# A change to a kernel

A Trainium2 kernel in Tile for eight cores. Each change is traced through the code before it is run; then its result is given, and at the end why.

## The inputs

From the reference program:

~~~python
D_MODEL = 1024
BATCH = 1
SEQ = 512
DEPTH = 2
CHUNK = 64
N_B_LAYERS = DEPTH // 2
N_A_LAYERS = DEPTH - N_B_LAYERS
SSM_EXPAND = 2
SSM_D_INNER = SSM_EXPAND * D_MODEL
SSM_HEAD_DIM = 64
SSM_HEADS = SSM_D_INNER // SSM_HEAD_DIM
SSM_GROUPS = 8
SSM_HEADS_PER_GROUP = SSM_HEADS // SSM_GROUPS
SSM_STATE = 128
SSM_CONV = 4
SSM_CONV_DIM = SSM_D_INNER + 2 * SSM_GROUPS * SSM_STATE
SSM_IN_DIM = 2 * SSM_D_INNER + 2 * SSM_GROUPS * SSM_STATE + SSM_HEADS
SSD_CHUNK = CHUNK
DT_MIN = 0.001
DT_MAX = 0.1
DIFF_HEAD_DIM = 64
DIFF_V_DIM = 2 * DIFF_HEAD_DIM
DIFF_HEADS = D_MODEL // DIFF_V_DIM
DIFF_WIDTH = DIFF_HEADS * DIFF_V_DIM
KV_DIM = DIFF_HEADS * 2 * DIFF_HEAD_DIM + DIFF_WIDTH
Q_BLOCK = 128
ALIBI_MAX_EXP = 8.0
EPS = 1e-5
kernel_name = "yoco_mamba2_diffattn_alibi_trunk"
_drawn_inputs = setup_float32
def setup_float32(seed: int = 0) -> dict:
    key = jax.random.key(0)
    ks = jax.random.split(key, 18)
    f32 = jnp.float32
    def nrm(k, shape, scale):
        return jax.random.normal(k, shape, f32) * scale
    def gain(k, shape):
        return 1.0 + 0.05 * jax.random.normal(k, shape, f32)
    x = jax.random.normal(ks[0], (BATCH, SEQ, D_MODEL), f32)
    a_norm_g = gain(ks[1], (N_A_LAYERS, D_MODEL))
    a_w_in = nrm(ks[2], (N_A_LAYERS, D_MODEL, SSM_IN_DIM), D_MODEL ** -0.5)
    a_conv_w = nrm(ks[3], (N_A_LAYERS, SSM_CONV, SSM_CONV_DIM), SSM_CONV ** -0.5)
    a_conv_b = nrm(ks[4], (N_A_LAYERS, SSM_CONV_DIM), 0.01)
    u = jax.random.uniform(ks[5], (N_A_LAYERS, SSM_HEADS), f32)
    dt0 = jnp.exp(u * (math.log(DT_MAX) - math.log(DT_MIN)) + math.log(DT_MIN))
    a_dt_bias = dt0 + jnp.log(-jnp.expm1(-dt0))
    a_a_log = jnp.log(jax.random.uniform(ks[6], (N_A_LAYERS, SSM_HEADS), f32, 1.0, 16.0))
    a_d_skip = gain(ks[7], (N_A_LAYERS, SSM_HEADS))
    a_gate_norm_g = gain(ks[8], (N_A_LAYERS, SSM_D_INNER))
    a_w_out = nrm(ks[9], (N_A_LAYERS, SSM_D_INNER, D_MODEL), SSM_D_INNER ** -0.5)
    kv_norm_g = gain(ks[10], (D_MODEL,))
    w_kv = nrm(ks[11], (D_MODEL, KV_DIM), D_MODEL ** -0.5)
    b_norm_g = gain(ks[12], (N_B_LAYERS, D_MODEL))
    b_w_in = nrm(ks[13], (N_B_LAYERS, D_MODEL, 2 * DIFF_WIDTH), D_MODEL ** -0.5)
    b_lambda = nrm(ks[14], (N_B_LAYERS, 4, DIFF_HEAD_DIM), 0.1)
    b_sub_g = gain(ks[15], (N_B_LAYERS, DIFF_V_DIM))
    b_w_out = nrm(ks[16], (N_B_LAYERS, DIFF_WIDTH, D_MODEL), DIFF_WIDTH ** -0.5)
    final_norm_g = gain(ks[17], (D_MODEL,))
    return {"x": x, "a_norm_g": a_norm_g, "a_w_in": a_w_in, "a_conv_w": a_conv_w,
            "a_conv_b": a_conv_b, "a_dt_bias": a_dt_bias, "a_a_log": a_a_log,
            "a_d_skip": a_d_skip, "a_gate_norm_g": a_gate_norm_g, "a_w_out": a_w_out,
            "kv_norm_g": kv_norm_g, "w_kv": w_kv, "b_norm_g": b_norm_g, "b_w_in": b_w_in,
            "b_lambda": b_lambda, "b_sub_g": b_sub_g, "b_w_out": b_w_out,
            "final_norm_g": final_norm_g}
def setup_float32(seed=0):
    import zlib
    import numpy as np
    out = dict(_drawn_inputs(seed))
    spreads = {}
    factors = {'a_conv_b': 5.005, 'kv_norm_g': 3.068, 'b_norm_g': 3.04, 'b_sub_g': 4.391}
    for name, (base, spread) in spreads.items():
        noise = np.random.default_rng([zlib.crc32(name.encode()), seed]).standard_normal(out[name].shape)
        drawn = base * np.exp(spread * noise) if base else spread * noise
        out[name] = __import__('jax').numpy.asarray(drawn.astype(out[name].dtype))
    for name, factor in factors.items():
        out[name] = (out[name] * factor).astype(out[name].dtype)
    return out
def setup_inputs():
    return {k: jnp.asarray(v).astype(jnp.bfloat16) for k, v in setup_float32(0).items()}
~~~

## The kernel

This version passes the check below. Parts that the changes do not touch are left out, as marked.

~~~python
import contextlib
import math
from concourse import mybir
import concourse.bass as bass
from concourse.libnrt import ArmIdentity
from concourse.replica_groups import get_dma_mask_from_physical
BF = mybir.dt.bfloat16
F32 = mybir.dt.float32
HF = mybir.dt.float16
ALU = mybir.AluOpType
AF = mybir.ActivationFunctionType
AX = mybir.AxisListType
GROUPS = [list(range(8))]
EPS = 1e-5
NP = 4
LAMBDA_INIT = 0.8 - 0.6 * math.exp(-0.3)
def input_shard_spec():
    eight = ("core_a", "core_b", "hbm")
    return {
        "a_w_out": (None, None, eight),
        "b_w_out": (None, None, eight),
        "final_norm_g": (eight,),
        "a_gate_norm_g": (None, eight),
        "a_dt_bias": (None, eight),
        "a_a_log": (None, eight),
        "a_d_skip": (None, eight),
    }
ET = mybir.EngineType
U16 = mybir.dt.uint16
def kernel(tc, ins, outs):
    nc = tc.nc
    out = outs[0][0]
    with tc.sbuf_pool(name="c", bufs=1) as cp, tc.sbuf_pool(name="w", bufs=2) as wp, \
            tc.psum_pool(name="ps", bufs=1) as pp:
        body(tc, nc, ins, out, cp, wp, pp)
NEARLY = 4
TANH = set()
AVAIL = dict(xT0=4.05, xT1=6.75, rows0=4.1, rows1=7.6, wx0=4.95, wx1=7.55, wdt=8.35, wb=9.85, rowsb=11.25, cb=11.25, wc=11.25, wz=12.85,
             rows2=12.9, xcol=13.6, wo=16.5, w40=22.0, lam4=22.3, subg=22.5, wob=23.9, fg=24.1)
PRIO = [
# ... lines 41 to 66 left out
FORCE = [
# ... lines 68 to 81 left out
LAT = {"PE": dict(PE=0.0, DVE=.2, ACT=.2, POOL=.2), "ACT": dict(PE=.18, DVE=.05, ACT=.14, POOL=.14),
       "DVE": dict(PE=.15, DVE=.12, ACT=.13, POOL=.16, NET=1.1), "POOL": dict(PE=.12, DVE=.07, ACT=.1, POOL=.1)}
COL = .0656 / 128
PHYS = {a.logical: a.pa for a in (ArmIdentity(k, n=128) for k in range(128))}
class Plan:
    def __init__(self, nbanks):
        self.ops, self.writers, self.avail, self.nbanks = [], {}, {}, nbanks
    def op(self, alts, r, w, al=None, extra=0.0):
        if isinstance(alts, tuple):
            alts = [alts]
        deps = set()
        for k in list(r) + list(w):
            deps.update(self.writers.get(k, ()))
        for k in r:
            assert k in self.writers or k in self.avail, k
        o = dict(alts=alts, deps=sorted(deps), r=r, w=w, al=al, extra=extra, i=len(self.ops),
                 ready=max([self.avail.get(k, 0.0) for k in r] + [0.0]))
        self.ops.append(o)
        for k in w:
            self.writers.setdefault(k, []).append(o["i"])
        return o["i"]
    def lat(self, a, ea, eb):
        return self.ops[a]["extra"] + LAT.get(ea, {}).get(eb, 0.0)
    def schedule(self, free, prio=None, force=None):
        ops = self.ops
        succ = [[] for _ in ops]
        for o in ops:
            for d in o["deps"]:
                succ[d].append(o["i"])
        tail = [0.0] * len(ops)
        for o in reversed(ops):
            e, du, _ = o["alts"][0]
# ... lines 114 to 121 left out
        while left:
            cand = []
            for i in left:
# ... lines 125 to 130 left out
                for e, du, fn in (o["alts"] if not force or force[i] < 0 else o["alts"][force[i]:force[i] + 1]):
# ... lines 132 to 134 left out
                    if best is None or t + du < best[1] - 1e-9:
                        best = (t, t + du, e, fn)
                cand.append((best[1], best, i))
            assert cand, "no bank left"
            _, b0, _ = min(cand, key=lambda c: (c[0], c[2]))
            conf = [c for c in cand if c[1][2] == b0[2] and c[1][0] < b0[1] - 1e-9]
            _, (t, f, e, fn), i = max(conf, key=lambda c: (tail[c[2]], -c[2]))
            o = ops[i]
            bank = None
# ... lines 144 to 150 left out
            for b in owner:
                if i in users[b] and not (users[b] & left):
                    banks[owner[b]] = f
            res.append((t, f, e, fn, i))
        self.owner = owner
        return sorted(res, key=lambda c: (c[0], c[4]))
def body(tc, nc, ins, out, cp, wp, pp):
    V, S, G, T = nc.vector, nc.scalar, nc.gpsimd, nc.tensor
    def const(shape, dt, name):
        return cp.tile(shape, dt, name=name)
    def tmp(shape, dt, name):
        return wp.tile(shape, dt, name=name)
    def ps(shape, dt=F32):
        return pp.tile(shape, dt, name="psb", tag="psb")
# ... lines 165 to 179 left out
    dtb = const([128, 4], BF, "dtb")
    alog = const([128, 4], BF, "alog")
    dsk = const([128, 4], BF, "dsk")
    xcol = const([128, 4, 128], BF, "xcol")
    wo = const([128, 16, 128], BF, "wo")
    w40 = const([128, 8, 4, 128], BF, "w40")
    w4 = const([128, 8, 4, 128], HF, "w4")
    wob = const([128, 8, 128], BF, "wob")
    lam4 = const([128, 4, 64], BF, "lam4")
    fg = const([128, 128], BF, "fg")
    subg = const([128, 128], BF, "subg")
    ld = nc.sync.dma_start
    la = nc.scalar.dma_start
    lg = nc.gpsimd.dma_start
    cw = ins["a_conv_w"][0]
    cb = ins["a_conv_b"]
    xT = [const([128, 8, 256], BF, f"xT{a}") for a in range(2)]
    nc.sync.dma_start_transpose(out=xT[0][:], in_=x[0:256, :])
    pid = nc.sync.partition_id()
    nc.sync.dma_start_transpose(out=xT[1][:], in_=x[256:512, :])
    la(out=rows0[:], in_=ins["a_norm_g"][0].rearrange("(k p) -> k p", p=128))
    pida = nc.scalar.partition_id()
    la(out=wx[:, 0:4, :], in_=win[:, 0:4, bass.ds(pida * 256 + 2048, 256)])
    la(out=wx[:, 4:8, :], in_=win[:, 4:8, bass.ds(pida * 256 + 2048, 256)])
    la(out=rows1[0:8, :], in_=cw[:, bass.ds(pida * 256, 256)].rearrange("k (b c) -> b k c", b=2))
    la(out=rows1[8:16, :], in_=cw.rearrange("k (s c) -> s k c", c=1024)[2:4, :, bass.ds(pida * 128, 128)])
    ld(out=wdt[:], in_=win[:, :, bass.ds(pid * 4 + 6144, 4)])
    ld(out=wb[:], in_=win[:, :, bass.ds(pid * 128 + 4096, 128)])
    ld(out=wc[:], in_=win[:, :, bass.ds(pid * 128 + 5120, 128)])
    ld(out=rowsb[0:2, :], in_=cb[0, bass.ds(pid * 256, 256)].rearrange("(b c) -> b c", b=2))
    ld(out=rowsb[2:4, :], in_=cb[0].rearrange("(s c) -> s c", c=1024)[2:4, bass.ds(pid * 128, 128)])
    if TANH:
        ld(out=cbrow[0:1, 0:2, :], in_=cb[:, bass.ds(pid * 256, 256)])
        ld(out=cbrow[0:1, 2:4, :], in_=cb.rearrange("o (s c) -> o s c", c=1024)[:, 2:4, bass.ds(pid * 128, 128)])
    ld(out=wz[:], in_=win[:, :, bass.ds(pid * 256, 256)])
    ld(out=rows2[0:2, :], in_=ins["a_gate_norm_g"][0].rearrange("(k p) -> k p", p=128))
    ld(out=rows2[2:10, :], in_=ins["kv_norm_g"][:].rearrange("(k p) -> k p", p=128))
    ld(out=rows2[10:18, :], in_=ins["b_norm_g"][0].rearrange("(k p) -> k p", p=128))
    ld(out=xcol[:], in_=x.rearrange("(q p) c -> p q c", p=128)[:, :, bass.ds(pid * 128, 128)])
    ld(out=wo[:], in_=ins["a_w_out"][0].rearrange("(k p) c -> p k c", p=128))
    wkv = ins["w_kv"][:, :].rearrange("(k p) c -> p k c", p=128)
    wqg = ins["b_w_in"][0].rearrange("(k p) c -> p k c", p=128)
    ld(out=w40[:, :, 0, :], in_=wqg[:, :, bass.ds(pid * 128, 128)])
    ld(out=w40[:, :, 1, :], in_=wqg[:, :, bass.ds(pid * 128 + 1024, 128)])
    ld(out=w40[:, :, 2, :], in_=wkv[:, :, bass.ds(pid * 128, 128)])
    ld(out=w40[:, :, 3, :], in_=wkv[:, :, bass.ds(pid * 128 + 1024, 128)])
    ld(out=lam4[:], in_=ins["b_lambda"][0].partition_broadcast(128))
    ld(out=subg[:], in_=ins["b_sub_g"][0].partition_broadcast(128))
    ld(out=wob[:], in_=ins["b_w_out"][0].rearrange("(k p) c -> p k c", p=128))
    ld(out=fg[:], in_=ins["final_norm_g"][:].partition_broadcast(128))
    yT = [const([128, 256], HF, f"yT{p}") for p in range(NP - 1)]
    e1 = [const([128, 8, 256], HF, f"e1_{p}") for p in range(NP - 1)]
    yL = [const([128, 128], HF, f"yL{b}") for b in range(2)]
    e1L = [const([128, 8, 128], HF, f"e1L_{b}") for b in range(2)]
    pay2 = [const([128, 130 if p < NP - 1 else 128], U16, f"pay2_{p}") for p in range(NP)]
    e2 = [const([128, 8, 130 if p < NP - 1 else 128], U16, f"e2_{p}") for p in range(NP)]
    pay2s = const([128, 2], U16, "pay2s")
    e2s = const([128, 8, 2], U16, "e2s")
    oT = [const([128, 128], HF, f"oT{p}") for p in range(NP)]
    e3 = [const([128, 8, 128], HF, f"e3_{p}") for p in range(NP)]
    pay4 = [const([128, 130], U16, f"pay4_{p}") for p in range(NP)]
    e4 = [const([128, 8, 130], U16, f"e4_{p}") for p in range(NP)]
    bankt = [pp.tile([128, 512], F32, name=f"bank{i}") for i in range(8)]
    P = Plan(7)
    P.avail.update(AVAIL)
    st = {}
    def bk(n, dt=F32):
        b = bankt[P.owner[n]]
        return b[:] if dt == F32 else b[:].bitcast(dt)
    def pe(n, cols):
        return n * max(.03, cols * COL)
    cc = None
    with contextlib.ExitStack() as stack, tc.manual_schedule(engines={ET.PE, ET.DVE, ET.Activation, ET.Pool}):
        def ag(dst, src, i, dur):
            kd = f"E{i}"
            def send():
                inc = cc.remote_dma_broadcast_einops(dst[:], src[:], remote_sem=cc.sems[i], repeat="R p f -> S p R f")
                cc.wait_inc(cc.sems[i], inc, acquire=[dst[:]])
            P.op(("POOL", .06, send), [f"pay{i}"], [f"trig{i}"], extra=.45)
            P.op(("NET", dur, None), [f"trig{i}"], [kd], extra=1.0)
        def to0(dst, src, i, dur):
            def send():
                for arm in tc.SwitchCoreId([ET.Pool], n=128):
                    r = arm.logical % 8
                    peers = [PHYS[arm.logical - r + j] for j in range(8)]
                    masks = [get_dma_mask_from_physical(q.phys, peers[0].phys) for q in peers]
                    cc.remote_dma(dst[:, r, :], src[:], remote_sem=cc.sems[i], pid=peers[0].pnc, routing_id=peers[0].rid, dma_engine_mask=masks[r])
                    if r == 0:
                        cc.wait_inc(cc.sems[i], sum(bin(m).count("1") for m in masks), acquire=[dst[:]])
            P.op(("POOL", .06, send), [f"pay{i}"], [f"trig{i}"], extra=.45)
            P.op(("NET", dur, None), [f"trig{i}"], [f"E{i}"], extra=1.0)
        ones_bf = const([128, 512], BF, "ones_bf")
        ident = const([128, 128], HF, "ident")
        identb = const([128, 128], BF, "identb")
        tri_le = const([128, 128], HF, "tri_le")
        tri_gt = const([128, 128], HF, "tri_gt")
        negh = const([128, 1], F32, "negh")
        ob = ones_bf[:, 0:128]
        V.memset(ones_bf[:], 1.0)
        V.memset(negh[:], -0.5)
        for p in range(NP):
            V.memset(e4[p][:], 0)
        P.avail.update(ones=1.0, negh=1.0)
        half_bf = const([128, 256], BF, "half_bf")
        P.op(("DVE", .27, lambda: V.memset(half_bf[:], 0.5)), [], ["half"])
        def asel(o, i, cm, step, op, ki, ko):
            P.op(("POOL", .24, lambda: G.affine_select(out=o, in_=i, pattern=[[step, 128]], compare_op=op, fill=0.0, base=0,
                                                       channel_multiplier=cm)), [ki], [ko])
        asel(ident[:], ob, 1, -1, ALU.is_equal, "ones", "ident")
        asel(identb[:], ob, 1, -1, ALU.is_equal, "ones", "identb")
        for k, t, src in (("alog", alog, "a_a_log"), ("dtb", dtb, "a_dt_bias"), ("dsk", dsk, "a_d_skip")):
            P.op(("POOL", .53, lambda t=t, src=src: lg(out=t[:], in_=ins[src][0].partition_broadcast(128))), ["ident"], [k], extra=2.6)
        asel(tri_le[:], ob, -1, 1, ALU.is_ge, "ones", "tri_le")
        asel(tri_gt[:], ob, 1, -1, ALU.is_gt, "ones", "tri_gt")
        alibi = const([128, 512], F32, "alibi")
        slt = const([128, 8], F32, "slt")
        nslope = const([128, 1], F32, "nslope")
        P.op(("POOL", .5, lambda: G.iota(alibi[:], pattern=[[1, 512]], base=-384, channel_multiplier=-1,
                                         allow_small_or_imprecise_dtypes=True)), [], ["iota"])
        def slopes():
            for i in range(8):
                V.memset(slt[:, i:i + 1], 2.0 ** -(i + 1))
            V.tensor_copy(nslope[:], slt[:, bass.ds(pidv, 1)])
        P.op(("DVE", 1.7, slopes), [], ["nslope"])
        P.op(("DVE", .6, lambda: V.scalar_tensor_tensor(alibi[:], alibi[:], -1.0, alibi[:], ALU.mult, ALU.max)), ["iota"], ["al1"])
        def al2():
            V.tensor_scalar(alibi[:], alibi[:], nslope[:], None, ALU.mult)
            V.memset(alibi[0:64, 448:512], 1e9)
        P.op(("DVE", .6, al2), ["al1", "nslope"], ["alibi"])
        uT = const([128, 4, 515], HF, "uT")
        P.op(("DVE", .02, lambda: V.memset(uT[:, :, 0:3], 0.0)), [], ["uT0"])
        def rstd(ss, key, name, scale, eps=EPS):
            ms, r = const([128, 1], F32, "ms" + name), const([128, 1], F32, "rs" + name)
            P.op([("DVE", .07, lambda: V.tensor_scalar(ms[:], ss, scale, eps, ALU.mult, ALU.add)),
                  ("POOL", .15, lambda: G.tensor_scalar(ms[:], ss, scale, eps, ALU.mult, ALU.add))], [key], ["ms" + name])
            P.op(("POOL", .51, lambda: G.tensor_tensor(r[:], ms[:], negh[:], ALU.pow)), ["ms" + name, "negh"], ["rs" + name])
            return r
        eps8, j8 = const([128, 8, 1], F32, "eps8"), const([128, 8, 1], F32, "j8")
        P.op(("DVE", .05, lambda: V.memset(eps8[:], EPS / 8)), [], ["eps8"])
        def rstd8(e, key, ms, name):
            r = const([128, 1], F32, "rs" + name)
            P.op(("DVE", .09, lambda: V.scalar_tensor_tensor(j8[:], e.bitcast(F32), 1.0 / 1024, eps8[:], ALU.mult, ALU.add,
                                                             accum_out=ms[:])), [key, "eps8"], ["ms" + name])
            P.op(("POOL", .51, lambda: G.tensor_tensor(r[:], ms[:], negh[:], ALU.pow)), ["ms" + name, "negh"], ["rs" + name])
            return r
        def scalemul(o, i, sc, n):
            return [("DVE", n[0], lambda: V.tensor_scalar(o, i, sc, None, ALU.mult)),
                    ("ACT", n[1], lambda: S.activation(o, i, AF.Copy, scale=sc))]
        def copy(o, i, nd, na, first="ACT"):
            a = [("ACT", na, lambda: S.copy(o, i)), ("DVE", nd, lambda: V.tensor_copy(o, i))]
            return a if first == "ACT" else a[::-1]
        cols1 = const([128, 28], F32, "cols1")
        diagw = const([128, 16, 128], HF, "diagw")
        hT = [const([128, 8, 256], HF, f"hT{a}") for a in range(2)]
        def hs(p, k):
            return hT[p // 2][:, k, 128 * (p % 2):128 * (p % 2) + 128]
        for n, t, lo, hi in (("0", rows0, 0, 8), ("1", rows1, 8, 24), ("b", rowsb, 24, 28)):
            P.op(("PE", .03, lambda n=n, t=t, m=hi - lo: T.transpose(bk("tpw" + n, BF)[:, 0:m], t[:], identb[0:m, 0:m])),
                 ["rows" + n, "identb"], ["tpw" + n], al="tpw" + n)
            P.op(("DVE", .09, lambda n=n, lo=lo, hi=hi: V.tensor_scalar(
                cols1[:, lo:hi], bk("tpw" + n, BF)[:, 0:hi - lo], 0.5 if n == "1" else 1.0, None, ALU.mult)), ["tpw" + n], ["cols" + n])
        junk = const([128, 512], BF, "junk")
        sqT = [const([128, 8, 256], BF, f"sqT{a}") for a in range(2)]
        rs4, rsh4 = const([128, 4], F32, "rs4"), const([128, 4], F32, "rsh4")
        rb = [const([128, 256], F32, f"rbx{a}") for a in range(2)]
        def norm(a):
            xa = xT[a]
            for i in range(2):
                o_, i_ = sqT[a][:, 4 * i:4 * i + 4, :], xa[:, 4 * i:4 * i + 4, :]
                P.op([("DVE", .56, lambda o_=o_, i_=i_: V.tensor_tensor(o_, i_, i_, ALU.mult)),
                      ("ACT", .95, lambda o_=o_, i_=i_: S.activation(o_, i_, AF.Square))], [f"xT{a}"], [f"sq{a}"])
            for i in range(4):
                def hd(i=i):
                    for k in (2 * i, 2 * i + 1):
                        V.tensor_scalar(hT[a][:, k, :], xa[:, k, :], cols1[:, k:k + 1], None, ALU.mult)
                def ha(i=i):
                    for k in (2 * i, 2 * i + 1):
                        S.activation(hT[a][:, k, :], xa[:, k, :], AF.Copy, scale=cols1[:, k:k + 1])
                def hp(i=i):
                    G.tensor_tensor(hT[a][:, 2 * i:2 * i + 2, :], xa[:, 2 * i:2 * i + 2, :],
                                    cols1[:, 2 * i:2 * i + 2].unsqueeze(2).to_broadcast([128, 2, 256]), ALU.mult)
                P.op([("DVE", .4, hd), ("ACT", .72, ha), ("POOL", 1.0, hp)], [f"xT{a}", "cols0"], [f"h{a}p{i}"])
            n, bn = f"ssx{a}", f"bcx{a}"
            def ssm():
                for q in range(2):
                    for k in range(8):
                        T.matmul(bk(n)[:, q:q + 1], sqT[a][:, k, 128 * q:128 * q + 128], ones_bf[:, 0:1], start=(k == 0), stop=(k == 7))
            P.op(("PE", pe(16, 1), ssm), [f"sq{a}", "ones"], [n], al=n)
            ms = const([128, 2], F32, f"msx{a}")
            r_ = rs4[:, 2 * a:2 * a + 2]
            P.op(("DVE", .07, lambda: V.tensor_scalar(ms[:], bk(n)[:, 0:2], 1.0 / 1024, EPS, ALU.mult, ALU.add)), [n], [f"msx{a}"])
            P.op(("POOL", .67, lambda: G.tensor_tensor(r_, ms[:], negh[:].to_broadcast([128, 2]), ALU.pow)), [f"msx{a}", "negh"], [f"rs{a}"])
            P.op([("POOL", .15, lambda: G.tensor_scalar(rsh4[:, 2 * a:2 * a + 2], r_, 0.5, 0.0, ALU.mult, ALU.add)),
                  ("DVE", .07, lambda: V.tensor_scalar(rsh4[:, 2 * a:2 * a + 2], r_, 0.5, None, ALU.mult))], [f"rs{a}"], [f"rsh{a}x"])
            dr = const([128, 256], HF, f"dr{a}")
            def drd():
                for q in range(2):
                    V.tensor_scalar(dr[:, 128 * q:128 * q + 128], ident[:], rs4[:, 2 * a + q:2 * a + q + 1], None, ALU.mult)
            P.op(("DVE", .32, drd), [f"rs{a}", "ident"], [f"dr{a}"])
            P.op(("PE", pe(1, 256), lambda: T.matmul(bk(bn)[:, 0:256], ob, dr[:], start=True, stop=True)), [f"dr{a}", "ones"], [bn], al=bn)
            P.op([("ACT", .26, lambda: S.copy(rb[a][:], bk(bn)[:, 0:256])), ("DVE", .33, lambda: V.tensor_copy(rb[a][:], bk(bn)[:, 0:256]))],
                 [bn], [f"rb{a}x"])
        for a in range(2):
            norm(a)
        for b in range(4):
            def dwp(b=b):
                G.tensor_tensor(diagw[:, 4 * b:4 * b + 4, :], ident[:].unsqueeze(1).to_broadcast([128, 4, 128]),
                                cols1[:, 8 + 4 * b:12 + 4 * b].unsqueeze(2).to_broadcast([128, 4, 128]), ALU.mult)
            def dwd(b=b):
                for k in range(4):
                    V.tensor_scalar(diagw[:, 4 * b + k, :], ident[:], cols1[:, 8 + 4 * b + k:9 + 4 * b + k], None, ALU.mult)
            def dwa(b=b):
                for k in range(4):
                    S.activation(diagw[:, 4 * b + k, :], ident[:], AF.Copy, scale=cols1[:, 8 + 4 * b + k:9 + 4 * b + k])
            P.op([("POOL", 1.0, dwp), ("DVE", .65, dwd), ("ACT", 1.17, dwa)], ["cols1", "ident"], [f"diagw{b}"])
        nega = const([128, 4], F32, "nega")
        P.op(("ACT", .1, lambda: S.activation(nega[:], alog[:], AF.Exp)), ["alog"], ["nega"])
        dcol = const([128, 2], F32, "dcol")
        diagd = const([128, 2, 128], HF, "diagd")
        dskv = dsk[:].rearrange("p (b t) -> p t b", t=2)
        def dd():
            V.tensor_copy(dcol[0:64, :], dskv[0:64, 0, :])
            V.tensor_copy(dcol[64:128, :], dskv[64:128, 1, :])
            for b in range(2):
                V.tensor_scalar(diagd[:, b, :], ident[:], dcol[:, b:b + 1], None, ALU.mult)
        P.op(("DVE", .6, dd), ["dsk", "ident"], ["diagd"])
        W = [wx[:, :, 0:128], wx[:, :, 128:256], wb, wc]
        xb = [const([128, 4, 256], HF, f"xb{a}") for a in range(2)]
        def uproj(a, g):
            n = f"u{a}{g}"
            w = 2 if g == 0 else 4
            for j in range(8 // w):
                def mm(j=j):
                    for i in range(2):
                        for k in range(w * j, w * j + w):
                            T.matmul(bk(n)[:, 256 * i:256 * i + 256], W[2 * g + i][:, k, :], hT[a][:, k, :], start=(j == 0 and i == 0 and k == 0),
                                     stop=(k == 7), skip_group_check=True)
                P.op(("PE", pe(2 * w, 256), mm), [f"h{a}p{i}" for i in range(w * j // 2, w * j // 2 + w // 2)] + ([f"wx{j // 2}"] if g == 0 else ["wb", "wc"]), [n], al=n if j == 0 else None)
            P.op(("DVE", .6, lambda: V.tensor_tensor(uT[:, 2 * g:2 * g + 2, 3 + 256 * a:259 + 256 * a], bk(n).rearrange("p (a b) -> p a b", a=2),
                                                     rb[a][:].unsqueeze(1).to_broadcast([128, 2, 256]), ALU.mult)), [n, f"rb{a}x"], [f"uT{a}{g}"])
        silus, tanhs = [], []
        def conv(a, g):
            n = f"c{a}{g}"
            def mm():
                for i in range(2):
                    b = 2 * g + i
                    for k in range(4):
                        T.matmul(bk(n)[:, 256 * i:256 * i + 256], diagw[:, b * 4 + k, :], uT[:, b, 256 * a + k:256 * a + k + 256],
                                 start=(k == 0), stop=(k == 3 and a not in TANH))
                    if a in TANH:
                        T.matmul(bk(n)[:, 256 * i:256 * i + 256], cbrow[:, b, :], half_bf[:], start=False, stop=True)
            P.op(("PE", pe(10 if a in TANH else 8, 256), mm), [f"uT{a}{g}", "uT0", f"uT0{g}", f"diagw{2 * g}", f"diagw{2 * g + 1}"]
                 + (["cb", "half"] if a in TANH else []), [n], al=n)
            if a in TANH:
                th = const([128, 512], HF, f"th{a}{g}")
                P.op(("ACT", .48, lambda: S.activation(th[:], bk(n), AF.Tanh)), [n, "tab0"], ["th" + n])
                P.op(("DVE", .6, lambda: V.scalar_tensor_tensor(xb[a][:, 2 * g:2 * g + 2, :], th[:].rearrange("p (a b) -> p a b", a=2), 1.0,
                                                                bk(n).rearrange("p (a b) -> p a b", a=2), ALU.add, ALU.mult)),
                     [n, "th" + n], [f"xb{a}{g}"])
                tanhs.append("th" + n)
                return
            for i in range(2):
                b = 2 * g + i
                P.op(("ACT", .36, lambda i=i, b=b: S.activation(xb[a][:, b, :], bk(n)[:, 256 * i:256 * i + 256], AF.Silu, scale=2.0, bias=cols1[:, 24 + b:25 + b])),
                     [n, "T1", "colsb"], [f"xb{a}{g}"])
            silus.append(f"xb{a}{g}")
        f16_ = [128, 4, 4]
        dtv, av, lnv, dt, adtf, adtr = (const(f16_, F32, n) for n in ("dtv", "av", "lnv", "dt", "adtf", "adtr"))
        adt = const(f16_, HF, "adt")
        e8 = const([128, 2, 4, 4], F32, "e8")
        R = [const([128, 4, 128], HF, f"R{p}") for p in range(NP)]
        def dtmm():
            for p in range(NP):
                for k in range(8):
                    T.matmul(bk("dp")[:, 4 * p:4 * p + 4], hs(p, k), wdt[:, k, :], start=(k == 0), stop=(k == 7))
        P.op(("PE", .85, dtmm), [f"h{a}p{i}" for a in range(2) for i in range(4)] + ["wdt"], ["dp"], al="dp")
        P.op(("DVE", .09, lambda: V.tensor_tensor(dtv[:], bk("dp")[:, 0:16].rearrange("p (a b) -> p a b", a=4),
                                                  rs4[:].unsqueeze(2).to_broadcast(f16_), ALU.mult)), ["dp", "rs0", "rs1"], ["dtv0"])
        P.op(("DVE", .09, lambda: V.tensor_tensor(dtv[:], dtv[:], dtb[:].unsqueeze(1).to_broadcast(f16_), ALU.add)), ["dtv0", "dtb"], ["dtv"])
        P.op(("DVE", .09, lambda: V.scalar_tensor_tensor(av[:], dtv[:], -1.0, dtv[:], ALU.mult, ALU.max)), ["dtv"], ["av"])
        def lns():
            S.activation(av[:], av[:], AF.Exp, scale=-1.0)
            S.activation(lnv[:], av[:], AF.Ln, bias=1.0)
# ... lines 463 to 467 left out
        P.op(("DVE", .09, lambda: V.scalar_tensor_tensor(dt[:], dtv[:], 0.0, lnv[:], ALU.max, ALU.add)), ["dtv", "lnv"], ["dt"])
        P.op(("DVE", .09, lambda: V.scalar_tensor_tensor(adtf[:], dt[:], -1.0, nega[:].unsqueeze(1).to_broadcast(f16_), ALU.mult, ALU.mult)),
             ["dt", "nega"], ["adtf"])
        P.op(("DVE", .08, lambda: V.tensor_copy(adt[:], adtf[:])), ["adtf"], ["adt"])
        P.op(("DVE", .08, lambda: V.tensor_copy(adtr[:], adt[:])), ["adt"], ["adtr"])
        def cums():
            adt2 = adt[:].rearrange("p a b -> p (a b)")
            T.matmul(bk("ap")[:, 0:16], tri_le[:], adt2, start=True, stop=True)
            T.matmul(bk("ap")[:, 16:32], ob, adt2, start=True, stop=True)
        P.op(("PE", .06, cums), ["adt", "tri_le", "ones"], ["ap"], al="ap")
        P.op(("ACT", .08, lambda: S.activation(e8[:].rearrange("p a b c -> p (a b c)"), bk("ap")[:, 0:32], AF.Exp)), ["ap", "tab0"], ["e8"])
        def mkR(p):
            def rp():
                G.tensor_tensor(R[p][:], tri_le[:].unsqueeze(1).to_broadcast([128, 4, 128]),
                                adtr[:, p, :].unsqueeze(2).to_broadcast([128, 4, 128]), ALU.mult)
            def rd():
                for hh in range(4):
                    V.tensor_scalar(R[p][:, hh, :], tri_le[:], adtr[:, p, hh:hh + 1], None, ALU.mult)
            def ra():
                for hh in range(4):
                    S.activation(R[p][:, hh, :], tri_le[:], AF.Copy, scale=adtr[:, p, hh:hh + 1])
            P.op([("POOL", 1.0, rp), ("DVE", .65, rd), ("ACT", 1.17, ra)], ["adtr", "tri_le"], [f"R{p}"])
        for a in range(2):
            for g in range(2):
# ... lines 492 to 495 left out
        def seg(p, tab):
            sg, dec = f"seg{p}", decs[p]
            P.op(("PE", pe(1, 512), lambda: T.matmul(bk(sg), tri_gt[:], R[p][:].rearrange("p a b -> p (a b)"), start=True, stop=True)),
                 [f"R{p}", "tri_gt"], [sg], al=sg)
            P.op(("ACT", .48, lambda: S.activation(dec[:].rearrange("p a b -> p (a b)"), bk(sg), AF.Exp)), [sg, tab], [f"dec{p}"])
# ... lines 501 to 511 left out
        def zproj(p):
            a, zn = p // 2, f"z{p}"
            def zp():
                for k in range(8):
                    T.matmul(bk(zn)[:, 0:256], hs(p, k), wz[:, k, :], start=(k == 0), stop=(k == 7))
            P.op(("PE", pe(8, 256), zp), [f"h{a}p{i}" for i in range(4)] + ["wz"], [zn], al=zn)
            P.op(("ACT", .28, lambda: S.activation(sz[p][:], bk(zn)[:, 0:256], AF.Silu, scale=rs4[:, p:p + 1])), [zn, "T1", f"rs{a}"], [f"sz{p}"])
            silus.append(f"sz{p}")
        for p in range(NP):
            zproj(p)
# ... lines 522 to 526 left out
        P.op(("DVE", .08, lambda: V.tensor_copy(cols2[:], bk("tpc", BF)[:, 0:18])), ["tpc"], ["cols2"])
        Sb = [const([128, 256], HF, f"Sb{p}") for p in range(NP - 1)]
        def v4(ap, n=4):
            return ap.rearrange("p (a b) -> p a b", a=n)
        def ssd(p):
            a = p // 2
            def xbp(b):
                return xb[a][:, b, 128 * (p % 2):128 * (p % 2) + 128]
            dec, M = decs[p], const([128, 4, 128], HF, f"M{p}")
            xdt, cbm = const([128, 4, 64], HF, f"xdt{p}"), const([128, 128], HF, f"cbm{p}")
            tr, cbn, yn_, yopn, stn, zn, tyn = (f"{n}{p}" for n in ("tr", "cbp", "y", "yop", "st", "z", "ty"))
            x0, x1 = f"xb{a}0", f"xb{a}1"
            def trx():
                for b in range(2):
                    T.transpose(bk(tr, HF)[:, b * 128:(b + 1) * 128], xbp(b), ident[:])
            P.op(("PE", pe(2, 128), trx), [x0, "ident"], [tr], al=tr)
            P.op(("DVE", .34, lambda: V.tensor_tensor(xdt[:], v4(bk(tr, HF)[:, 0:256]),
                                                      dt[:, p, :].unsqueeze(2).to_broadcast([128, 4, 64]), ALU.mult)),
                 [tr, "dt"], [f"xdt{p}"])
            def cbt():
                T.matmul(bk(cbn)[:, 0:128], xbp(2), xbp(3), start=True, stop=True)
                if p < NP - 1:
                    T.transpose(bk(cbn, HF)[:, 256:384], xbp(2), ident[:])
            P.op(("PE", pe(2, 128), cbt), [x1, "ident"], [cbn], al=cbn)
            P.op(("DVE", .2, lambda: V.tensor_tensor(cbm[:], bk(cbn)[:, 0:128], tri_le[:], ALU.mult)), [cbn, "tri_le"], [f"cbm{p}"])
            P.op(("DVE", .34, lambda: V.tensor_tensor(M[:], dec[:], cbm[:].unsqueeze(1).to_broadcast([128, 4, 128]), ALU.mult)),
                 [f"cbm{p}", f"dec{p}"], [f"M{p}"])
            if p < NP - 1:
                btok, x2 = const([128, 128], HF, f"btok{p}"), const([128, 4, 64], HF, f"x2_{p}")
                P.op([("ACT", .16, lambda: S.copy(btok[:], bk(cbn, HF)[:, 256:384])),
                      ("DVE", .13, lambda: V.tensor_copy(btok[:], bk(cbn, HF)[:, 256:384]))], [cbn], [f"btok{p}"])
                P.op([("DVE", .34, lambda: V.tensor_tensor(x2[:], xdt[:], dec[:, :, 127:128].to_broadcast([128, 4, 64]), ALU.mult)),
                      ("POOL", .57, lambda: G.tensor_tensor(x2[:], xdt[:], dec[:, :, 127:128].to_broadcast([128, 4, 64]), ALU.mult))],
                     [f"xdt{p}", f"dec{p}"], [f"x2{p}"])
                P.op(("PE", pe(1, 256), lambda: T.matmul(bk(stn)[:, 0:256], btok[:], x2[:].rearrange("p a b -> p (a b)"), start=True, stop=True)),
# ... lines 562 to 564 left out
                          ("DVE", .33, lambda: V.tensor_copy(Sb[0][:], bk(stn)[:, 0:256]))], [stn], ["Sb0"])
                else:
                    sd = const([128, 256], F32, f"sd{p}")
                    P.op([("POOL", .57, lambda: G.tensor_tensor(v4(sd[:]), v4(Sb[p - 1][:]), e8[:, 1, p, :].unsqueeze(2).to_broadcast([128, 4, 64]), ALU.mult)),
                          ("DVE", .34, lambda: V.tensor_tensor(v4(sd[:]), v4(Sb[p - 1][:]), e8[:, 1, p, :].unsqueeze(2).to_broadcast([128, 4, 64]), ALU.mult))],
                         [f"Sb{p - 1}", "e8"], [f"sd{p}"])
                    P.op(("DVE", .34, lambda: V.tensor_tensor(Sb[p][:], sd[:], bk(stn)[:, 0:256], ALU.add)), [f"sd{p}", stn], [f"Sb{p}"])
# ... lines 572 to 575 left out
                P.op(("DVE", .34, lambda: V.tensor_tensor(v4(yo[:]), v4(bk(yopn)[:, 0:256]),
                                                          e8[:, 0, p, :].unsqueeze(2).to_broadcast([128, 4, 64]), ALU.mult)),
                     [yopn, "e8"], [f"yo{p}"])
            def yd():
                y = bk(yn_)
                for b in range(2):
                    T.matmul(y[:, b * 128:(b + 1) * 128], xbp(b), diagd[:, b, :], start=(b == 0), stop=False, skip_group_check=True)
                for hh in range(4):
                    T.matmul(y[:, hh * 64:(hh + 1) * 64], M[:, hh, :], xdt[:, hh, :], start=False,
                             stop=(hh == 3 and p == 0), skip_group_check=True)
                if p > 0:
                    T.matmul(y[:, 0:256], ident[:], yo[:], start=False, stop=True, skip_group_check=True)
# ... lines 588 to 591 left out
            ss = const([128, 1], F32, f"ssg{p}")
            P.op([("POOL", .1, lambda: G.memset(ug[:, 256:257], 16.0 * math.sqrt(EPS))),
                  ("DVE", .05, lambda: V.memset(ug[:, 256:257], 16.0 * math.sqrt(EPS)))], [], [f"uge{p}"])
            P.op(("DVE", .34, lambda: V.tensor_tensor(ug[:, 0:256], bk(yn_)[:, 0:256], sz[p][:], ALU.mult)), [yn_, f"sz{p}"], [f"ug{p}"])
            P.op(("ACT", .4, lambda: S.activation(junk[:, 0:257], ug[:], AF.Square, scale=1.0 / 16, accum_out=ss[:])), [f"ug{p}", f"uge{p}"], [f"ssg{p}"])
            P.op(("POOL", .51, lambda: G.tensor_tensor(r[:], ss[:], negh[:], ALU.pow)), [f"ssg{p}", "negh"], [f"rsg{p}"])
            yn = const([128, 256], HF, f"yn{p}")
            P.op(scalemul(yn[:], ug[:, 0:256], r[:], (.26, .4)), [f"ug{p}", f"rsg{p}"], [f"yn{p}"])
            def ty():
                for b in range(2):
                    T.transpose(bk(tyn, HF)[:, b * 128:(b + 1) * 128], yn[:, b * 128:(b + 1) * 128], ident[:])
            if p < NP - 1:
                P.op(("PE", pe(2, 128), ty), [f"yn{p}", "ident"], [tyn], al=tyn)
                def yta():
                    for b in range(2):
                        S.activation(yT[p][:, 128 * b:128 * b + 128], bk(tyn, HF)[:, 128 * b:128 * b + 128], AF.Copy, scale=cols2[:, b:b + 1])
                P.op([("DVE", .34, lambda: V.tensor_tensor(v4(yT[p][:], 2), v4(bk(tyn, HF)[:, 0:256], 2),
                                                           cols2[:, 0:2].unsqueeze(2).to_broadcast([128, 2, 128]), ALU.mult)),
                      ("ACT", .5, yta)], [tyn, "cols2"], [f"pay{p}"])
                ag(e1[p], yT[p], p, 1.46)
            else:
                for b in range(2):
                    def ty1(b=b):
                        T.transpose(bk(f"{tyn}{b}", HF)[:, 0:128], yn[:, b * 128:(b + 1) * 128], ident[:])
                    k = p if b == 0 else 16
                    P.op(("PE", pe(1, 128), ty1), [f"yn{p}", "ident"], [f"{tyn}{b}"], al=f"{tyn}{b}")
                    P.op([("DVE", .16, lambda b=b: V.tensor_scalar(yL[b][:], bk(f"{tyn}{b}", HF)[:, 0:128], cols2[:, b:b + 1], None, ALU.mult)),
                          ("ACT", .25, lambda b=b: S.activation(yL[b][:], bk(f"{tyn}{b}", HF)[:, 0:128], AF.Copy, scale=cols2[:, b:b + 1]))],
                         [f"{tyn}{b}", "cols2"], [f"pay{k}"])
                    ag(e1L[b], yL[b], k, .73)
        for p in range(NP):
# ... lines 623 to 625 left out
        def lam1():
            for i in range(2):
                V.scalar_tensor_tensor(lj[:], lam4[:, 2 * i, :], 1.0, lam4[:, 2 * i + 1, :], ALU.mult, ALU.mult, accum_out=lt[:, i:i + 1])
        def lam2():
            V.scalar_tensor_tensor(neglam[:], le[:, 1:2], -LAMBDA_INIT, le[:, 0:1], ALU.add, ALU.subtract)
            V.tensor_scalar(subg2[:], subg[:], 0.5 * (1.0 - LAMBDA_INIT), None, ALU.mult)
# ... lines 632 to 634 left out
        for i in range(2):
            for k in range(8):
                c = (10 if i == 0 else 2) + k
                o_, i_ = w4[:, k, 2 * i:2 * i + 2, :], w40[:, k, 2 * i:2 * i + 2, :]
                sc = cols2[:, c:c + 1]
                P.op([("POOL", .57, lambda o_=o_, i_=i_, sc=sc: G.tensor_tensor(o_, i_, sc.unsqueeze(2).to_broadcast([128, 2, 128]), ALU.mult))]
                     + scalemul(o_, i_, sc, (.2, .36)), ["w40", "cols2"], ["w4"])
        def wout(p):
            n, sn = f"x1_{p}", f"sp{p}"
            sq = const([128, 128], BF, f"sq{p}")
            def part(b):
                if b != 1:
                    T.matmul(bk(n)[:, 0:128], xcol[:, p, :], identb[:], start=True, stop=False)
                for i in range(16):
                    if b is None or i % 2 == b:
                        e = e1[p][:, i // 2, (i % 2) * 128:(i % 2 + 1) * 128] if b is None else e1L[b][:, i // 2, :]
                        T.matmul(bk(n)[:, 0:128], wo[:, i, :], e, start=False, stop=(i == 15))
# ... lines 652 to 657 left out
            o_ = pay2[p][:, 0:128].bitcast(HF)
            P.op([("DVE", .2, lambda: V.tensor_copy(o_, bk(n)[:, 0:128])), ("ACT", .16, lambda: S.copy(o_, bk(n)[:, 0:128]))], [n], [f"pay{4 + p}"])
            P.op(("PE", .03, lambda: T.matmul(bk(sn)[:, 0:1], sq[:], ones_bf[:, 0:1], start=True, stop=True)), [f"sq{p}", "ones"], [sn], al=sn)
            s_ = (pay2[p][:, 128:130] if p < NP - 1 else pay2s[:]).bitcast(F32)
            P.op([("DVE", .06, lambda: V.tensor_copy(s_, bk(sn)[:, 0:1])), ("ACT", .08, lambda: S.copy(s_, bk(sn)[:, 0:1]))], [sn],
                 [f"pay{4 + p}b" if p < NP - 1 else "pay17"])
            if p < NP - 1:
                P.writers[f"pay{4 + p}"] = P.writers[f"pay{4 + p}"] + P.writers[f"pay{4 + p}b"]
            ag(e2[p], pay2[p], 4 + p, .74)
            if p == NP - 1:
                ag(e2s, pay2s, 17, .1)
        QT = [const([128, 128], HF, f"QT{p}") for p in range(NP)]
        KT = const([128, 512], HF, "KT")
        Vt = [const([128, 128], HF, f"Vt{p}") for p in range(NP)]
        Gt = [const([128, 128], F32, f"Gt{p}") for p in range(NP)]
        def qkv(p):
            E = f"E{4 + p}"
            x1 = [e2[p][:, k, 0:128].bitcast(HF) for k in range(8)]
            s2 = const([128, 1], F32, f"s2{p}")
            r = rstd8(e2[p][:, :, 128:130], E, s2, f"h{p}") if p < NP - 1 else rstd8(e2s[:], "E17", s2, f"h{p}")
            R_ = f"rsh{p}"
            qn, bn, vn = f"qk{p}", f"bc{p}", f"vg{p}"
            def qkm():
                for m in range(2):
                    for k in range(8):
                        T.matmul(bk(qn)[:, 128 * m:128 * m + 128], w4[:, k, 2 * m, :], x1[k], start=(k == 0), stop=(k == 7))
            P.op(("PE", pe(16, 128), qkm), [E, "w4"], [qn], al=qn)
            dg = const([128, 128], HF, f"dg{p}")
            P.op(("DVE", .16, lambda: V.tensor_scalar(dg[:], ident[:], r[:], None, ALU.mult)), [R_, "ident"], [f"dg{p}"])
            qs = const([128, 256], F32, f"qs{p}")
            P.op([("ACT", .26, lambda: S.copy(qs[:], bk(qn)[:, 0:256])), ("DVE", .33, lambda: V.tensor_copy(qs[:], bk(qn)[:, 0:256]))], [qn], [f"qs{p}"])
            P.op(("PE", pe(1, 128), lambda: T.matmul(bk(bn)[:, 0:128], ob, dg[:], start=True, stop=True)), [f"dg{p}", "ones"], [bn], al=bn)
            P.op(("DVE", .2, lambda: V.scalar_tensor_tensor(QT[p][:], qs[:, 0:128], -0.125, bk(bn)[:, 0:128], ALU.mult, ALU.mult)), [bn, f"qs{p}"], [f"QT{p}"])
            P.op(("DVE", .2, lambda: V.tensor_tensor(KT[:, 128 * p:128 * (p + 1)], qs[:, 128:256], bk(bn)[:, 0:128], ALU.mult)), [bn, f"qs{p}"], [f"KT{p}"])
            tg, g1, rh = const([128, 128], F32, f"tg{p}"), const([128, 128], F32, f"g1{p}"), const([128, 1], F32, f"rh{p}")
            def vgm():
                for k in range(8):
                    T.matmul(v4(bk(vn)[:, 0:256], 2), x1[k], w4[:, k, 1::2, :], start=(k == 0), stop=(k == 7))
            P.op(("PE", pe(8, 256), vgm), [E, "w4"], [vn], al=vn)
            P.op([("ACT", .25, lambda: S.activation(Vt[p][:], bk(vn)[:, 128:256], AF.Copy, scale=r[:])),
                  ("DVE", .2, lambda: V.tensor_scalar(Vt[p][:], bk(vn)[:, 128:256], r[:], None, ALU.mult))], [vn, R_], [f"V{p}"])
            P.op([("POOL", .15, lambda: G.tensor_scalar(rh[:], r[:], 0.5, 0.0, ALU.mult, ALU.add)),
                  ("DVE", .07, lambda: V.tensor_scalar(rh[:], r[:], 0.5, None, ALU.mult))], [R_], [f"rh{p}"])
            P.op(("ACT", .25, lambda: S.activation(tg[:], bk(vn)[:, 0:128], AF.Tanh, scale=rh[:])), [vn, f"rh{p}", "exptab"], [f"tg{p}"])
            P.op(("DVE", .2, lambda: V.scalar_tensor_tensor(g1[:], tg[:], 1.0, bk(vn)[:, 0:128], ALU.add, ALU.mult)), [f"tg{p}", vn], [f"g1{p}"])
            P.op(("DVE", .26, lambda: V.scalar_tensor_tensor(Gt[p][:], g1[:], r[:], subg2[:], ALU.mult, ALU.mult)), [f"g1{p}", R_, "subg2"], [f"G{p}"])
        def attn(p):
            L = 128 * (p + 1)
            cs, mn, rc = (const([128, 2], F32, f"{n}{p}") for n in ("cs", "mn", "rc"))
            pm = [const([128, L], HF, f"pm{p}{i}") for i in range(2)]
            d = [const([128, 128], HF, f"d{p}{i}") for i in range(2)]
            for i in range(2):
                n = f"s{p}{i}"
                sb = const([128, L], F32, f"sb{p}{i}")
                P.op(("PE", pe(1, L), lambda i=i, n=n: T.matmul(bk(n)[:, 0:L], QT[p][64 * i:64 * i + 64, :], KT[64 * i:64 * i + 64, 0:L], start=True, stop=True)),
                     [f"QT{p}"] + [f"KT{j}" for j in range(p + 1)], [n], al=n)
                P.op(("DVE", .19 + .135 * p, lambda i=i, n=n, sb=sb: V.tensor_tensor_reduce(
                    out=sb[:, 0:L], in0=bk(n)[:, 0:L], in1=alibi[:, 512 - L:512], scale=1.0, scalar=3e38,
                    op0=ALU.add, op1=ALU.min, accum_out=mn[:, i:i + 1])), [n, "alibi"], [f"sb{p}{i}"], extra=.02)
                P.op(("ACT", .39 + .105 * p, lambda i=i, sb=sb: S.activation(pm[i][:, 0:L], sb[:, 0:L], AF.Exp, bias=mn[:, i:i + 1], scale=-1.0,
                                                                            accum_out=cs[:, i:i + 1])), [f"sb{p}{i}", "exptab"], [f"pm{p}{i}"])
            P.op(("DVE", .08, lambda: V.reciprocal(rc[:], cs[:])), [f"pm{p}0", f"pm{p}1"], [f"rc{p}"])
            P.op(scalemul(d[0][:], ident[:], rc[:, 0:1], (.16, .29)), [f"rc{p}", "ident"], [f"d{p}"])
            P.op(("DVE", .22, lambda: V.tensor_scalar(d[1][:], ident[:], rc[:, 1:2], neglam[:], ALU.mult, ALU.mult)), [f"rc{p}", "neglam"], [f"d{p}b"])
            n, on_, tn = f"wT{p}", f"o{p}", f"to{p}"
            ws = const([128, 4, 128], HF, f"ws{p}")
            def wts():
                for kb in range(p + 1):
                    o_ = bk(n)[:, kb * 128:(kb + 1) * 128]
                    T.matmul(o_, pm[0][:, kb * 128:(kb + 1) * 128], d[0][:], start=True, stop=False)
                    T.matmul(o_, pm[1][:, kb * 128:(kb + 1) * 128], d[1][:], start=False, stop=True)
            P.op(("PE", pe(2 * (p + 1), 128), wts), [f"d{p}", f"d{p}b"], [n], al=n)
            hb = (p + 1) // 2
            w2 = ws[:].rearrange("p a b -> p (a b)")
            wk = []
            for lo, hi in ((0, hb), (hb, p + 1)):
                if hi > lo:
                    nn = hi - lo
                    wk.append(f"ws{p}{lo}")
                    P.op([("ACT", .05 + .108 * nn, lambda lo=lo, hi=hi: S.copy(w2[:, 128 * lo:128 * hi], bk(n)[:, 128 * lo:128 * hi])),
                          ("DVE", .07 + .133 * nn, lambda lo=lo, hi=hi: V.tensor_copy(w2[:, 128 * lo:128 * hi], bk(n)[:, 128 * lo:128 * hi]))],
                         [n], [wk[-1]])
            def pv():
                for kb in range(p + 1):
                    T.matmul(bk(on_)[:, 0:128], ws[:, kb, :], Vt[kb][:], start=(kb == 0), stop=(kb == p))
            P.op(("PE", pe(p + 1, 128), pv), wk + [f"V{j}" for j in range(p + 1)], [on_], al=on_)
            so, on = const([128, 1], F32, f"so{p}"), const([128, 128], HF, f"on{p}")
            P.op(("ACT", .25, lambda: S.activation(junk[:, 0:128], bk(on_)[:, 0:128], AF.Square, accum_out=so[:])), [on_], [f"so{p}"])
            r = rstd(so[:], f"so{p}", f"o{p}", 1.0 / 128)
            P.op(("DVE", .26, lambda: V.scalar_tensor_tensor(on[:], bk(on_)[:, 0:128], r[:], Gt[p][:], ALU.mult, ALU.mult)),
                 [on_, f"rso{p}", f"G{p}"], [f"on{p}"])
            P.op(("PE", pe(1, 128), lambda: T.transpose(bk(tn, HF)[:, 0:128], on[:], ident[:])), [f"on{p}", "ident"], [tn], al=tn)
            P.op([("DVE", .13, lambda: V.tensor_copy(oT[p][:], bk(tn, HF)[:, 0:128])), ("ACT", .16, lambda: S.copy(oT[p][:], bk(tn, HF)[:, 0:128]))],
                 [tn], [f"pay{8 + p}"])
            ag(e3[p], oT[p], 8 + p, .73)
        def proj(p):
            n = f"x2p{p}"
            def mm():
                T.matmul(bk(n)[:, 0:128], pay2[p][:, 0:128].bitcast(HF), ident[:], start=True, stop=False)
                for k in range(8):
                    T.matmul(bk(n)[:, 0:128], e3[p][:, k, :], wob[:, k, :], start=False, stop=(k == 7))
            P.op(("PE", pe(9, 128), mm), [f"E{8 + p}", "wob", "ident"], [n], al=n)
            P.op(("ACT", .25, lambda: S.activation(junk[:, 0:128], bk(n)[:, 0:128], AF.Square, accum_out=pay4[p][:, 128:130].bitcast(F32))),
                 [n], [f"pay{12 + p}b"])
            P.op(("DVE", .2, lambda: V.tensor_tensor(pay4[p][:, 0:128].bitcast(HF), bk(n)[:, 0:128], fg[:], ALU.mult)), [n, "fg"], [f"pay{12 + p}"])
            P.writers[f"pay{12 + p}"] = P.writers[f"pay{12 + p}"] + P.writers[f"pay{12 + p}b"]
            to0(e4[p], pay4[p], 12 + p, .18)
        def final(p):
            s5, o = const([128, 1], F32, f"s5{p}"), xT[p // 2][:, 4 * (p % 2):4 * (p % 2) + 4, :].rearrange("p a b -> p (a b)")
            r = rstd8(e4[p][:, :, 128:130], f"E{12 + p}", s5, f"f{p}")
            def fin():
                V.tensor_scalar(o.rearrange("p (a b) -> p a b", a=8), e4[p][:, :, 0:128].bitcast(HF), r[:], None, ALU.mult)
            def store():
                nc.sync.dma_start(out=out[128 * p:128 * (p + 1), :], in_=o)
            P.op(("DVE", .4, fin), [f"rsf{p}"], [f"out{p}"])
            P.op(("NET", .79, store), [f"out{p}"], [f"store{p}"], extra=1.9)
        for p in range(NP):
            wout(p)
        for p in range(NP):
            qkv(p)
        for p in range(NP):
            attn(p)
        for p in range(NP):
            proj(p)
        for p in range(NP):
            final(p)
        res = P.schedule({"PE": 1.0, "DVE": 1.6, "ACT": 3.2, "POOL": 1.1, "NET": 0.0}, PRIO, FORCE)
        last = 1.3
        for t, f, e, fn, i in res:
            if cc is None and t > 12.0:
                cc = stack.enter_context(tc.collective(replica_groups=GROUPS, shared_outs=[b[:] for b in e1 + e1L + e2 + [e2s] + e3 + e4], sems=18))
            if e == "PE":
                n, c = t - last, .43 if t < 6 else .27
                if n > .35:
                    for _ in range(int((n - (.3 if t < 8 else .05)) / c)):
                        T.matmul(bankt[7][:], ob, ones_bf[:], start=True, stop=True)
                last = f
            if fn:
                fn()
~~~

## The check

Each version is built for the chip and then run in the instruction-level simulator with its race detector on. The run must end, and the outputs must be finite and agree with the reference within bounds. A version can fail by a data race, a semaphore race, a deadlock, NaN or inf, wrong values, a read of memory that it has not written, or a refusal by the build. The simulator fills memory that was never written with NaN and refuses most reads of bytes that still belong to an earlier tile. Tile gives a tile its slot at its first write; tiles of one tag take their slots in the order in which the code first writes them, while other ready work may be reordered; a deadlock over slots is found when the kernel is built. The race detector takes semaphore waits and drains, with what follows from them, as order. Queue order serves between TensorE's matmuls and transposes, except in the row-tile case below; on another engine it does not order a compute instruction's write after an earlier compute instruction's read, whatever the distance. It also counts as data races, when nothing orders them, two engines on one PSUM bank and 32-partition quadrant, reads included; two matmuls from different row tiles of one tiling mode into one bank and quadrant; and two Pool instructions in which different Q7 cores both read or both write the same 16 partitions, the cores being counted from each operand's start partition. A wait on an engine's compute instruction covers its earlier compute instructions. Most reads of SBUF or PSUM bytes last written under another tensor's name are refused, padding included.

## Change 1, to the kernel above

~~~diff
--- before.py
+++ after.py
@@ -257,17 +257,25 @@
                 cc.wait_inc(cc.sems[i], inc, acquire=[dst[:]])
             P.op(("POOL", .06, send), [f"pay{i}"], [f"trig{i}"], extra=.45)
             P.op(("NET", dur, None), [f"trig{i}"], [kd], extra=1.0)
-        def to0(dst, src, i, dur):
+        ready4 = []
+        def to0(p):
+            i = 12 + p
             def send():
+                ready4.append(p)
+                if len(ready4) < NP:
+                    return
                 for arm in tc.SwitchCoreId([ET.Pool], n=128):
                     r = arm.logical % 8
                     peers = [PHYS[arm.logical - r + j] for j in range(8)]
                     masks = [get_dma_mask_from_physical(q.phys, peers[0].phys) for q in peers]
-                    cc.remote_dma(dst[:, r, :], src[:], remote_sem=cc.sems[i], pid=peers[0].pnc, routing_id=peers[0].rid, dma_engine_mask=masks[r])
+                    for q in ready4:
+                        cc.remote_dma(e4[q][:, r, :], pay4[q][:], remote_sem=cc.sems[12 + q], pid=peers[0].pnc,
+                                      routing_id=peers[0].rid, dma_engine_mask=masks[r])
                     if r == 0:
-                        cc.wait_inc(cc.sems[i], sum(bin(m).count("1") for m in masks), acquire=[dst[:]])
-            P.op(("POOL", .06, send), [f"pay{i}"], [f"trig{i}"], extra=.45)
-            P.op(("NET", dur, None), [f"trig{i}"], [f"E{i}"], extra=1.0)
+                        for q in ready4:
+                            cc.wait_inc(cc.sems[12 + q], sum(bin(m).count("1") for m in masks), acquire=[e4[q][:]])
+            P.op(("POOL", .06, send), [f"pay{i}"], [f"trig{i}", "sent"], extra=.6)
+            P.op(("NET", .08, None), [f"trig{i}"], [f"E{i}"], extra=1.0)
         ones_bf = const([128, 512], BF, "ones_bf")
         ident = const([128, 128], HF, "ident")
         identb = const([128, 128], BF, "identb")
@@ -316,10 +324,10 @@
             return r
         eps8, j8 = const([128, 8, 1], F32, "eps8"), const([128, 8, 1], F32, "j8")
         P.op(("DVE", .05, lambda: V.memset(eps8[:], EPS / 8)), [], ["eps8"])
-        def rstd8(e, key, ms, name):
+        def rstd8(e, key, ms, name, after=()):
             r = const([128, 1], F32, "rs" + name)
             P.op(("DVE", .09, lambda: V.scalar_tensor_tensor(j8[:], e.bitcast(F32), 1.0 / 1024, eps8[:], ALU.mult, ALU.add,
-                                                             accum_out=ms[:])), [key, "eps8"], ["ms" + name])
+                                                             accum_out=ms[:])), [key, "eps8", *after], ["ms" + name])
             P.op(("POOL", .51, lambda: G.tensor_tensor(r[:], ms[:], negh[:], ALU.pow)), ["ms" + name, "negh"], ["rs" + name])
             return r
         def scalemul(o, i, sc, n):
@@ -761,10 +769,10 @@
                  [n], [f"pay{12 + p}b"])
             P.op(("DVE", .2, lambda: V.tensor_tensor(pay4[p][:, 0:128].bitcast(HF), bk(n)[:, 0:128], fg[:], ALU.mult)), [n, "fg"], [f"pay{12 + p}"])
             P.writers[f"pay{12 + p}"] = P.writers[f"pay{12 + p}"] + P.writers[f"pay{12 + p}b"]
-            to0(e4[p], pay4[p], 12 + p, .18)
+            to0(p)
         def final(p):
             s5, o = const([128, 1], F32, f"s5{p}"), xT[p // 2][:, 4 * (p % 2):4 * (p % 2) + 4, :].rearrange("p a b -> p (a b)")
-            r = rstd8(e4[p][:, :, 128:130], f"E{12 + p}", s5, f"f{p}")
+            r = rstd8(e4[p][:, :, 128:130], f"E{12 + p}", s5, f"f{p}", ["sent"])
             def fin():
                 V.tensor_scalar(o.rearrange("p (a b) -> p a b", a=8), e4[p][:, :, 0:128].bitcast(HF), r[:], None, ALU.mult)
             def store():
~~~

### Trace

1. Hunks in order.
 - `to0(dst, src, i, dur)` becomes `to0(p)` with a list `ready4`. Three of the four `send` closures return early. The last emits one `tc.SwitchCoreId` block with four `cc.remote_dma` per arm (`pay4[q]` [128, 130] U16 to `e4[q][:, r, :]`, semaphores 12 to 15), and four `cc.wait_inc` where `r == 0`.
 - The send op also writes the plan key `"sent"`, its `extra` becomes .6, and the NET op becomes .08.
 - `rstd8` gains `after=()`, added to the read keys.
 - `proj` calls `to0(p)`.
 - `final` passes `["sent"]`. No tile, PSUM bank or pool tag is added.

2. Which `send` runs last, and in what order? `P.op` gathers dependencies with `for k in list(r) + list(w): deps.update(self.writers.get(k, ()))`. The write keys are included, so the send of p=1 depends on the send of p=0 through `"sent"`, p=2 on 0 and 1, and p=3 on 0, 1 and 2. Each send needs its predecessor plus the `extra` of .6, so start times rise strictly. `res` is sorted by `(c[0], c[4])`, and `fn()` runs in that order. First trip: `ready4=[0]`, length 1 < 4, return. Second: [0,1], return. Third: [0,1,2], return. Fourth: [0,1,2,3], emit. Exactly one block is emitted, and no closure can run after it and emit another.

3. Is every `pay4[q]` written in program order before the block reads it? Send q has read key `pay{12+q}`. The line `P.writers[f"pay{12 + p}"] = P.writers[f"pay{12 + p}"] + P.writers[f"pay{12 + p}b"]` makes both writers its dependencies: the DVE product into columns 0:128 and the ACT `accum_out` into columns 128:130. It runs before `to0(p)` in `proj`, so the send sees both. The fourth send follows the other three, so all eight writes have been emitted by then. The DMA reads all 130 columns, and 128 + 2 = 130 are written under the tile's own name. Parts of `schedule` are left out; what shows is `left`, `deps` and the final sort, and the same mechanism orders every other op here.

4. Do later writes to `pay4[q]` overtake the DMA reads, which are now issued later? The only writers of `pay4[p]` are the two ops in `proj(p)`, once each. Nothing recycles the tile, because `cp` has `bufs=1` and a distinct name for each p. Delaying the read meets no later writer.

5. Can `final` read `e4` before the wait is traced? This is the obvious danger, because `E12` is written by a NET op hanging on `trig12`, and the send behind `trig12` now emits nothing. Without another edge, `rstd8` for p=0 could be emitted ahead of the block and read the zeros of `V.memset(e4[p][:], 0)`. The hunk adds `*after`, so its reads are `E12`, `eps8` and `sent`. All `proj(p)` calls come before the `final(p)` loop, hence `writers["sent"]` holds four sends when `final(0)` is planned. The assertion `k in self.writers or k in self.avail` is satisfied too. `rstd8` for every p is therefore emitted after the fourth send. The second reader, `fin`, needs `rsf{p}`, which comes from the Pool `pow` after `rstd8`. That closes the read on the emission side; on the chip, `acquire=[e4[q][:]]` covers each of the four tiles.

6. Semaphore arithmetic on rank 0. For semaphore 12+q, each of the eight ranks issues one `remote_dma` with mask `masks[r]`, and the wait expects `sum(bin(m).count("1") for m in masks)`, the total over r=0..7. Does the batching put two transfers on one semaphore? No: q=0 uses `sems[12]`, q=1 `sems[13]`, q=2 `sems[14]`, q=3 `sems[15]`. That matters, since the Trainium skill's DMA page warns that two in-flight DMAs sharing one semaphore can fill each other's counts. Here each in-flight tile has its own. `sems=18` covers indices 0 to 17, with 16 and 17 used by `ag`.

7. Destinations: rank r writes `e4[q][:, r, :]`, a [128, 130] slice matching the source. The eight ranks cover r=0..7 without overlap, and the four q are four tiles. `e4` is still in `shared_outs`. The zeroing memset comes at the very start, while the collective is entered at `t > 12.0`; the diff moves neither.

8. Name capture: `for q in peers` sits inside a list comprehension with its own scope, so `for q in ready4` is unaffected. The closure's `p` is the parameter of `to0`, fixed per call. `peers[0].pnc` and `.rid` address group member 0, as the removed line did. Operand kinds are those of the removed call.

9. Could the block hang? Rank 0 issues its own four sends before its four waits, inside the same arm. Its peers' sends must not need anything that rank 0 emits after that point. Peers need `e3` from rank 0, sent by `ag(e3[p], oT[p], 8 + p, .73)`. The fourth send depends on all of `proj(0..3)`, each reading `E8` to `E11`, which hang on those four sends. So rank 0's Pool has emitted every earlier broadcast ahead of the block, and the attention work feeding them also precedes it. On the Pool after it come only the `pow` ops of `final`. On DVE, each `rstd8` that waits stands behind everything the block needs, again because of `sent`. No cycle appears.

10. Neighbours after the block: four `rstd8` ops now cluster on DVE, all writing the shared `j8`. A same-engine write after write on one tile is tracked by Tile, as is `ms` to `pow`. `fin` writes `xT[p // 2]` halves: p=0 takes k 0:4, p=1 takes 4:8, p=2 and 3 likewise in `xT[1]`. Those slices are disjoint, and the readers of `xT` belong to `norm`, which the chain to `proj` depends on. The stores read the same slices on SP under tracked dependencies.

11. `PRIO` and `FORCE` may go by op index, and their contents are left out. `to0` still adds two ops and `rstd8` two, each with the same number of alternatives, so `force[i]` indexes the same ops. `final` takes no bank, and the send chain holds none, so the late delay does not keep PSUM occupied.

12. Weighing: no fault survived. The riskiest new access is `rstd8` reading `e4[0]` after a send that emitted nothing; it is closed by `[key, "eps8", *after]` together with `["sent"]`. What remains uncertain is how the builder merges four acquires from a conditional arm, which the Trainium skill does not say. The forecast is that the version passes.

Verdict before the run: it passes the check (chance of passing: 87 in 100).

### Result

The version passed the check.

## Why change 1 passed

A near version failed with a data race:

~~~text
concourse.bass_interp.WorkerRaceCondition: Worker process crashed during simulation: 1 (exit code 1)
Worker 1 raised bass_rust.RaceCondition: Multi-core race on e4_0_192: prior op issued by core 4, current op issued by core 0 (detected on core 0)
READ(e4_0_192) without proper synchronization with prior op WRITE(e4_0_192) that updates collective_12_88 to 8, but this READ only waited on collective_12_88 >= 0.
[cut]
~~~

From that version to this one:

~~~diff
--- before.py
+++ after.py
@@ -328,6 +328,6 @@
             r = const([128, 1], F32, "rs" + name)
             P.op(("DVE", .09, lambda: V.scalar_tensor_tensor(j8[:], e.bitcast(F32), 1.0 / 1024, eps8[:], ALU.mult, ALU.add,
-                                                             accum_out=ms[:])), [key, "eps8"], ["ms" + name])
-            P.op(("POOL", .51, lambda: G.tensor_tensor(r[:], ms[:], negh[:], ALU.pow)), ["ms" + name, "negh", *after], ["rs" + name])
+                                                             accum_out=ms[:])), [key, "eps8", *after], ["ms" + name])
+            P.op(("POOL", .51, lambda: G.tensor_tensor(r[:], ms[:], negh[:], ALU.pow)), ["ms" + name, "negh"], ["rs" + name])
             return r
         def scalemul(o, i, sc, n):
~~~

The change emits all four transfers and their `cc.wait_inc` calls in the last `send`, while `E12` hangs on `trig12`, whose `send` now returns early. The place most easily broken is therefore the DVE read of `e4[p]` in `rstd8`.

The deciding rule comes from the tools' settled facts: `cc.wait_inc` only declares a count. By default, as here, it executes nothing, and this core's later reads or writes of the `acquire=` buffers wait for it. A read emitted before the call gets no wait.

The line that keeps it right is `[key, "eps8", *after]` on that DVE op, with `["sent"]` passed by `final`. `"sent"` is written by all four sends, so the read is emitted after the block.

The near version put `*after` on the Pool `ALU.pow` op instead. That op reads `ms` and not `e4`, so the DVE read stayed free to be emitted before the declaration. Its message fits: core 0's `READ(e4_0_192)` "only waited on collective_12_88 >= 0", against a write from core 4 that raises the semaphore to 8. The differing lines move only `*after`.

Cores other than rank 0 declare nothing in their arms. By the settled facts, the join pads them to the largest total.

On a chip. No chip run of this version is shown, and a pass in the simulator leaves that open.

The trace in hindsight. The forecast was right, and for the right cause: step 5 found that a read planned on `E12` alone could precede the block, and closed it with `*after` on the DVE op. The near version's race confirms that danger.

The counts hold: one emitted block, eight `pay4` writes, 128 + 2 = 130 columns, semaphores 12 to 15 within `sems=18`.

The pass settles step 12's doubt about four acquires declared in one arm. Step 9's hang question closes more simply for Pool, since `cc.wait_inc` as called here holds no engine; the DVE reads of `e4` do wait, and for them the step's argument stands. Steps 2 and 3 lean on `schedule`, partly left out, and step 11 on unprinted `PRIO` and `FORCE`; step 3 and step 11 say so.

To carry over. When sends are gathered into one later block, check that the op which itself reads each receive buffer, rather than a consumer further down, is emitted after the `cc.wait_inc` that names that buffer in `acquire=`.
